# A change to a kernel

A Trainium2 kernel in Tile. Each change is traced through the code before it is run; then its result is given, and at the end why.

## The inputs

From the reference program:

~~~python
D_MODEL = 2048
BATCH = 1
SEQ = 512
DEPTH = 1
HEAD_DIM = 128
N_HEADS_A = D_MODEL // 256
N_KV_A = max(1, N_HEADS_A // 4)
N_HEADS_B = D_MODEL // 256
GRID_W = 64
NA_ROWS = 8
NA_COLS = 16
Q_BLOCK = 128
ROPE_THETA = 10000.0
ROPE_AXIS_DIM = HEAD_DIM // 2
D_FF = -(-(8 * D_MODEL) // (3 * 256)) * 256
NORM_EPS = 1e-6
IN_SPLITS = (
    N_HEADS_A * HEAD_DIM,
    N_KV_A * HEAD_DIM,
    N_KV_A * HEAD_DIM,
    N_HEADS_B * HEAD_DIM,
    N_HEADS_B * HEAD_DIM,
    N_HEADS_B * HEAD_DIM,
    D_MODEL,
    D_MODEL,
)
D_IN = sum(IN_SPLITS)
kernel_name = "hybrid_gqa_natten_gated_encoder_block"
_drawn_inputs = setup_inputs
def setup_inputs(seed: int = 0) -> dict:
    key = jax.random.key(seed)
    ks = jax.random.split(key, 20)
    f32 = jnp.float32
    D = D_MODEL
    def w(k, shape, fan_in):
        return jax.random.normal(k, shape, f32) * (fan_in ** -0.5)
    def gain(k, shape):
        return 1.0 + 0.05 * jax.random.normal(k, shape, f32)
    return {
        "x": jax.random.normal(ks[0], (BATCH, SEQ, D), f32),
        "c": jax.random.normal(ks[1], (BATCH, D), f32),
        "w_ada": w(ks[2], (DEPTH, D, 6 * D), D) * 0.5,
        "b_ada": 0.02 * jax.random.normal(ks[3], (DEPTH, 6 * D), f32),
        "norm1_w": gain(ks[4], (DEPTH, D)),
        "w_in": w(ks[5], (DEPTH, D, D_IN), D),
        "q_norm_w": gain(ks[6], (DEPTH, HEAD_DIM)),
        "k_norm_w": gain(ks[7], (DEPTH, HEAD_DIM)),
        "nat_rpb": 0.1 * jax.random.normal(ks[8], (DEPTH, N_HEADS_B, 2 * NA_ROWS - 1, 2 * NA_COLS - 1), f32),
        "w_oa": w(ks[9], (DEPTH, N_HEADS_A * HEAD_DIM, D), N_HEADS_A * HEAD_DIM),
        "w_ob": w(ks[10], (DEPTH, N_HEADS_B * HEAD_DIM, D), N_HEADS_B * HEAD_DIM),
        "w_out": w(ks[11], (DEPTH, D, D), D),
        "norm2_w": gain(ks[12], (DEPTH, D)),
        "w_ffn_gate": w(ks[13], (DEPTH, D, D_FF), D),
        "w_ffn_up": w(ks[14], (DEPTH, D, D_FF), D),
        "w_ffn_down": w(ks[15], (DEPTH, D_FF, D), D_FF),
        "final_w": gain(ks[16], (D,)),
    }
def setup_inputs(seed=0):
    import zlib
    import numpy as np
    out = dict(_drawn_inputs(seed))
    spreads = {}
    factors = {'b_ada': 3.074,
     'norm1_w': 8.0,
     'q_norm_w': 8.0,
     'k_norm_w': 8.0,
     'nat_rpb': 8.0,
     'norm2_w': 3.782}
    for name, (base, spread) in spreads.items():
        noise = np.random.default_rng([zlib.crc32(name.encode()), seed]).standard_normal(out[name].shape)
        drawn = base * np.exp(spread * noise) if base else spread * noise
        out[name] = __import__('jax').numpy.asarray(drawn.astype(out[name].dtype))
    for name, factor in factors.items():
        out[name] = (out[name] * factor).astype(out[name].dtype)
    return out
~~~

## The kernel

This version passes the check below. Parts that the changes do not touch are left out, as marked.

~~~python
import functools
import itertools
from contextlib import ExitStack
import numpy as np
import concourse.bass as bass
import concourse.tile as tile
from concourse import mybir
from concourse._compat import with_exitstack
from concourse.masks import make_identity
F32 = mybir.dt.float32
F32R = mybir.dt.float32r
AF = mybir.ActivationFunctionType
ALU = mybir.AluOpType
AX = mybir.AxisListType
P = 128
D = 2048
T = 512
NT = T // P
KT = D // P
HD = 128
GRID_W = 64
ROWS = T // GRID_W
WIN = 16
HALF = WIN // 2
DFF = 5632
FT = DFF // P
# ... lines 27 to 29 left out
QA, KA, VA, QB, KB, VB, GA, GB = 0, 1024, 1280, 1536, 2560, 3584, 4608, 6656
RPB_R, RPB_C = 2 * ROWS - 1, 2 * WIN - 1
TB_PAD = 240
TB_LEN = 945
TB_RUN = 720
# ... lines 35 to 43 left out
    col = (t % GRID_W).astype(np.float32)
# ... lines 45 to 65 left out
def encoder_block(ctx: ExitStack, tc, xp, c, vrows, w_mod, w_gmod, b_ada, w_in, q_norm_w, k_norm_w, tb,
                  w_oa, w_ob, w_out, w_gate, w_up, w_down, final_w, rope, wmask, out):
    nc = tc.nc
    V, S, G = nc.vector, nc.scalar, nc.gpsimd
    const = ctx.enter_context(tc.tile_pool(name="const", bufs=1))
    small = ctx.enter_context(tc.tile_pool(name="small", bufs=4))
    ps = ctx.enter_context(tc.tile_pool(name="ps", bufs=1, space=bass.MemoryType.PSUM))
    edge = ctx.enter_context(tc.tile_pool(name="edge", bufs=1, side="right"))
    edge.tile([P, 56], F32, name="edge")
    wp = tc.alloc_tile_pool(name="wp", bufs=3, side="right")
    io = tc.alloc_tile_pool(name="io", bufs=3, side="right")
    wbufs = {"raw": 4, "w": 3, "pad": 0, "at": 0}
    def wtile(tag):
        at = wbufs["at"]
        return wp.tile([P, 1024 + wbufs["pad"]], F32R, tag=tag, name=tag, bufs=wbufs["w"])[:, at:at + 1024]
    dram = ctx.enter_context(tc.tile_pool(name="dram", bufs=1, space=bass.MemoryType.DRAM))
    def bank(tag):
        return ps.tile([P, 512], F32, tag=tag, name=tag, bufs={"mm": 4, "S": 2, "T": 1, "Y": 1}[tag])
# ... lines 84 to 90 left out
    def split(hi, lo, src, eng=V):
        ins = S.activation(hi, src, AF.Copy)
        if wbufs.get("pin"):
            tc.keep_in_program_order(ins)
        eng.tensor_sub(lo, src, hi)
    def pair(pool, tag, width, bufs):
        return (pool.tile([P, width], F32R, tag=tag + "h", name=tag + "h", bufs=bufs),
                pool.tile([P, width], F32R, tag=tag + "l", name=tag + "l", bufs=bufs))
    def mm3(o, lh, ll, rh, rl, start, stop, **kw):
        nc.tensor.matmul(o, lh, rh, start=start, stop=False, **kw)
        nc.tensor.matmul(o, lh, rl, start=False, stop=False, **kw)
        nc.tensor.matmul(o, ll, rh, start=False, stop=stop, **kw)
    def unit(w, k0, nk, c0, ncol, buf=()):
        pool, tag, bufs = buf or (wp, "raw", wbufs["raw"])
        raw = pool.tile([P, 1024], F32, tag=tag, name=tag, bufs=bufs)
# ... lines 106 to 108 left out
    def wsplit(w, k0, nk, c0, ncol, eng=V):
        raw, _ = unit(w, k0, nk, c0, ncol)
        hi, lo = wtile("whi"), wtile("wlo")
        split(hi[:, :nk * ncol], lo[:, :nk * ncol], raw, eng)
        v = lambda t: t[:, :nk * ncol].rearrange("p (k n) -> p k n", k=nk)
        return v(hi), v(lo)
    def raw_tile(name):
        return wp.tile([P, 1024], F32, tag="raw", name=name, bufs=wbufs["raw"])
    bg = []
    later = []
    between = []
# ... lines 120 to 122 left out
    def pump():
# ... lines 124 to 131 left out
    def form1(ws, c0, g, xs, banks, evac, eng=V):
        nk = 8 // g
        n = len(xs)
        for k0 in range(0, n, nk):
            m = min(nk, n - k0)
            for w, bs in zip(ws, banks):
                hi, lo = wsplit(w, k0, m, c0, g * P, eng)
                for kk in range(m):
                    xh, xl = xs[k0 + kk]
                    for j in range(g):
                        sl = slice(j * P, (j + 1) * P)
# ... lines 143 to 148 left out
    def form2(w, c0, xs, evac, r0=0, eng=V, tiles=range(NT), tags=("mm",) * NT):
        n = len(xs)
        banks = {i: bank(t) for i, t in zip(tiles, tags)}
        for k0 in range(0, n, 2):
            m = min(2, n - k0)
            hi, lo = wsplit(w, r0 + k0, m, c0, 512, eng)
            for kk in range(m):
                xh, xl = xs[k0 + kk]
                for i in tiles:
                    sl = slice(i * P, (i + 1) * P)
                    mm3(banks[i], xh[:, sl], xl[:, sl], hi[:, kk], lo[:, kk], k0 + kk == 0, k0 + kk == n - 1)
            step()
            pump()
        for i in tiles:
            evac(i, banks[i])
# ... lines 164 to 177 left out
    def square(src, acc):
        junk = io.tile([P, 512], F32, tag="io", name="junk")
        return S.activation(junk, src, AF.Square, accum_out=acc)
    def row_rstd(acc):
        ssq = small.tile([P, 1], F32, tag="ssq", name="ssq")
        V.reduce_sum(ssq, acc, axis=AX.X)
# ... lines 184 to 189 left out
    pin = tc.keep_in_program_order
# ... lines 191 to 200 left out
    vrow = io.tile([P, 512], F32, tag="io", name="vrow")[:112, :P]
# ... lines 202 to 224 left out
        V.tensor_scalar(b_s, b_s, 1.0, None, op0=ALU.add)
    abuf = []
    def gate_sums(g, q, acc):
        G.memset(acc, 0.0)
        col = (2 + 3 * g) * D + q * 512
        nc.sync.dma_start(acc[0:1, :], b_ada[:, col:col + 512])
        for k0 in range(0, KT, 2):
            _, r3 = unit(w_gmod, k0, 2, g * D + q * 512, 512, abuf)
            for e in range(2):
                tc.keep_in_program_order(V.scalar_tensor_tensor(
                    acc, r3[:, e], cact[:, k0 + e:k0 + e + 1], acc, op0=ALU.mult, op1=ALU.add))
            yield
    def gate_row(dst, q, acc, tag):
        hi, lo = (io.tile([P, 512], F32R, tag="io", name="ada_s") for _ in range(2))
        split(hi, lo, acc)
        y = bank(tag)
        nc.tensor.matmul(y, ones_r, hi, start=True, stop=False)
        nc.tensor.matmul(y, ones_r, lo, start=False, stop=True)
        o = io.tile([P, 512], F32, tag="io", name="ada_o")
        S.activation(o[0:1, :], y[0:1, :], AF.Copy)
        nc.sync.dma_start(dst[q], o[0:1, :])
    def gate1(q):
        acc = io.tile([P, 512], F32, tag="acc", name="acc", bufs=2)
# ... lines 248 to 252 left out
    def ada_mod(m, k, cb, to, pool, tag, bufs, mine=lambda ins: ins):
        s, b_s, nw, t, b_t = to
        y = small.tile([P, 2, 2], F32, tag="mod", name="mod")
        for j in range(2):
            r0 = (2 * m + 1 - j) * D + k * P
            for e in range(2):
                es = slice(e * 1024, (e + 1) * 1024)
                raw = pool.tile([P, 1024], F32, tag=tag, name="araw", bufs=bufs)
# ... lines 261 to 296 left out
        for _ in range(n):
# ... lines 298 to 315 left out
    def h_tile(k):
# ... lines 317 to 321 left out
        at = dict(scale=s1[:, k:k + 1], bias=t1[:, k:k + 1])
        S.activation(h[:, :T], tp, AF.Identity, **at)
        hf = io.tile([P, T], F32, tag="io", name="hf")
# ... lines 325 to 327 left out
    def kv_w(k, n):
        hi, lo = wsplit(w_in, k, n, KA, 512)
        wkv.update({k + e: (hi[:, e], lo[:, e]) for e in range(n)})
    def kv_mm(k):
        for i in range(NT):
            sl = slice(i * P, (i + 1) * P)
# ... lines 334 to 338 left out
    def block(c0, b, i, ws, ks, a0, k):
        sl = slice(i * P, (i + 1) * P)
# ... lines 341 to 346 left out
    def group_w(c0, a0, k):
        ws = {}
        for k0 in range(a0, k + 1, 2):
            m = min(2, k + 1 - k0)
            hi, lo = wsplit(w_in, k0, m, c0, 512)
# ... lines 352 to 356 left out
    kqw = [wtile(t) for t in ("whi", "wlo")]
# ... lines 358 to 360 left out
    A, B = (QA, GA), (GA + 512, GA + 1024, GA + 1536)
# ... lines 362 to 374 left out
    for m, (ks, work, sums, tiles) in enumerate(stages):
        ahead = []
        if m == 1:
            c0, a0, k = B[0], 0, 1
            ws = group_w(c0, a0, k)
# ... lines 380 to 387 left out
        for groups, a0, k in work:
            for c0 in groups:
                if m == 0:
                    ws = {0: wq} if c0 == QA else group_w(c0, a0, k)
                elif not (ahead and n == 0):
                    ws = group_w(c0, a0, k)
                for i in range(4):
# ... lines 395 to 400 left out
                    acc = accs[c0][i]
# ... lines 402 to 420 left out
    def gates(dst, base, j0, j1, eng=V):
# ... lines 422 to 431 left out
            junk = io.tile([P, 512], F32, tag="io", name="junk")[:, :HD]
            S.activation(junk, src[:, h * HD:(h + 1) * HD], AF.Square, accum_out=acc[:, h:h + 1])
    def norm_rope(src, nh, i, r, w, dst):
# ... lines 435 to 438 left out
        for h in range(nh):
            hs = slice(h * HD, (h + 1) * HD)
# ... lines 441 to 448 left out
        hi, lo = (d.rearrange("p (h t) -> p h t", h=nh)[:, :, i * P:(i + 1) * P] for d in dst)
# ... lines 450 to 453 left out
        for i, src in enumerate(srcs):
# ... lines 455 to 477 left out
    def softmax(pool, src, scale, w, bufs=2):
        mx = small.tile([P, 1], F32, tag="mx", name="mx")
        V.reduce_max(mx, src, axis=AX.X)
# ... lines 481 to 483 left out
        S.activation(e, src, AF.Exp, bias=mx, scale=scale, accum_out=sm)
        rs = small.tile([P, 1], F32, tag="rs", name="rs")
        V.reciprocal(rs, sm)
        if w == T:
            S.activation(e, e, AF.Copy, scale=rs)
        else:
            V.tensor_scalar(e, e, rs, None, op0=ALU.mult)
        return e
    def att_a(h, q, j, kv):
        kh, kl = (t[:, kv * T:(kv + 1) * T] for t in kT)
        vs = slice(kv * HD, (kv + 1) * HD)
        pts = []
        for i in range(NT):
            if i % 2 == 0:
                pts.append(pair(p_a, "pt", 2 * T, 3))
            sl = slice(j * T + i * P, j * T + (i + 1) * P)
            sc = bank("S")
            mm3(sc, q[0][:, sl], q[1][:, sl], kh, kl, True, True)
            e = softmax(p_a, sc, SCALE, T)
            tp = bank("T")
            for k in range(NT):
                nc.tensor.transpose(tp[:, k * P:(k + 1) * P], e[:, k * P:(k + 1) * P], ident)
            hi, lo = (t.rearrange("p (k q) -> p k q", k=NT)[:, :, i % 2 * P:(i % 2 + 1) * P] for t in pts[-1])
            split(hi, lo, tp.rearrange("p (k q) -> p k q", k=NT))
        yb = bank("Y")
        for n, pt in enumerate(pts):
            ys = yb[:, n * 256:(n + 1) * 256]
            for k in range(NT):
                ks = slice(k * 256, (k + 1) * 256)
                mm3(ys, vA[k][0][:, vs], vA[k][1][:, vs], pt[0][:, ks], pt[1][:, ks], k == 0, k == NT - 1)
# ... lines 514 to 516 left out
    q = pair(p_a, "q", 4 * T, 1)
    for i, r in enumerate(rstds(q1, 4)):
        between.extend((None, functools.partial(norm_rope, q1[i], 4, i, r, nw["q"], q)))
# ... lines 520 to 524 left out
    g1_d = [dram.tile([1, 512], F32, name=f"g1d{q}") for q in range(4)]
    g2_d = [dram.tile([1, 512], F32, name=f"g2d{q}") for q in range(4)]
    p_ar = tc.alloc_tile_pool(name="p_ar", bufs=1, side="right")
    abuf[:] = [p_ar, "araw", 2]
    bg.extend(ada_mod(1, k, cb, (s2, b_sc2, n2, t2, b_sh2), *abuf) for k in range(KT))
    bg.extend(gate1(q) for q in range(4))
    gates(sg_b, GB, 4, 12)
    p_b = tc.alloc_tile_pool(name="p_b", bufs=1, side="right")
    msk = p_b.tile([P, 7 * P], F32, name="msk")
    nc.sync.dma_start(msk, wmask)
    KR = [(0, 2), (0, 3), (1, 4), (2, 4)]
    MS = [3 * P, 0, 0, 5 * P]
    def bias_of(h):
        raw = p_b.tile([P, 768], F32, tag="braw", name="braw", bufs=1)[:, :TB_RUN]
        for cc in range(WIN):
            o = (WIN - 1 - cc) * RPB_R
            nc.sync.dma_start(raw[cc * ROWS:(cc + 1) * ROWS, :], tb[h * ROWS:(h + 1) * ROWS, o:o + TB_RUN])
        bm = p_b.tile([P, 7 * P], F32, tag="bm", name="bm", bufs=2)
        r3 = raw.rearrange("p (c r) -> p c r", r=RPB_R)
        for o, b0, nb in ((0, 0, 3), (3, 1, 2), (5, 0, 2)):
            sl = slice(o * P, (o + nb) * P)
            G.tensor_add(bm[:, sl].rearrange("p (c r) -> p c r", r=ROWS),
                         r3[:, b0 * WIN:(b0 + nb) * WIN, :ROWS],
                         msk[:, sl].rearrange("p (c r) -> p c r", r=ROWS))
        return bm
    def att_b(h, q, k, v, vs):
        bm = bias_of(h)
        pt = [t.rearrange("p (k q) -> p k q", k=NT) for t in pair(p_b, "pt", NT * T, 1)]
        for i in range(NT):
            sl = slice(i * P, (i + 1) * P)
            k0, k1 = KR[i]
            w = (k1 - k0) * P
            sc = bank("S")
            ks = slice(k0 * P, k1 * P)
            mm3(sc[:, :w], q[0][:, sl], q[1][:, sl], k[0][:, ks], k[1][:, ks], True, True)
            s = p_b.tile([P, 384], F32, tag="sb", name="sb", bufs=2)[:, :w]
            V.scalar_tensor_tensor(s, sc[:, :w], SCALE, bm[:, MS[i]:MS[i] + w], op0=ALU.mult, op1=ALU.add)
            e = softmax(p_b, s, 1.0, w, 3)
            tp = bank("T")
            for j in range(k1 - k0):
                nc.tensor.transpose(tp[:, j * P:(j + 1) * P], e[:, j * P:(j + 1) * P], ident)
            split(pt[0][:, k0:k1, sl], pt[1][:, k0:k1, sl], tp[:, :w].rearrange("p (k q) -> p k q", q=P))
        yb = bank("Y")
        qr = {0: (0, 2), 1: (0, 3), 2: (1, 4), 3: (2, 4)}
        for n, kk in enumerate((1, 2, 0, 3)):
            a, b = qr[kk]
            qs = slice(a * P, b * P)
            mm3(yb[:, qs], v[kk][0][:, vs], v[kk][1][:, vs], pt[0][:, kk, qs], pt[1][:, kk, qs],
                n == 0, n == NT - 1, skip_group_check=True)
        keep_y(8 + h, yb)
        pump()
    for half in range(2):
        v = [pair(p_b, "v", 512, NT) for _ in range(NT)]
        form2(w_in, VB + half * 512, hT, lambda i, b: split(*v[i], b))
        for hp in range(2):
            h0 = half * 4 + hp * 2
            qk = [pair(p_b, "qk", T, 6) for _ in range(4)]
            form1([w_in], QB + h0 * HD, 2, hT, [[bank("mm"), bank("mm")]], lambda w, j, b: split(*qk[j], b))
            form1([w_in], KB + h0 * HD, 2, hT, [[bank("mm"), bank("mm")]], lambda w, j, b: split(*qk[2 + j], b))
            for j in range(2):
                att_b(h0 + j, qk[j], qk[2 + j], v, slice((hp * 2 + j) * HD, (hp * 2 + j + 1) * HD))
    p_b.release()
    p_y = tc.alloc_tile_pool(name="p_y", bufs=1, side="right")
    yT = [pair(p_y, f"y{k}", T, 1) for k in range(KT)]
    for h in range(KT):
        yr = p_y.tile([P, T], F32, tag="yr", name="yr", bufs=2)
        nc.sync.dma_start(yr, y_d[h])
        split(*yT[h], yr)
    gates(sg_b, GB, 12, KT)
    p_cb.release()
    p_h.release()
    gpool = tc.alloc_tile_pool(name="gpool", bufs=1, side="left")
    gate = gpool.tile([P, D], F32, name="gate1")
    p_m = tc.alloc_tile_pool(name="p_m", bufs=1, side="left")
    mT = [pair(p_m, f"m{k}", T, 1) for k in range(KT)]
    def gated(src, dst):
        def evac(w, j, b):
            g = io.tile([P, T], F32, tag="io", name="g")
            nc.sync.dma_start(g, src[j])
            S.activation(g, g, AF.Sigmoid)
            o = p_y.tile([P, T], F32, tag="o", name="o", bufs=4)
            V.tensor_mul(o, g, b)
            dst.append(o)
        return evac
    for j in range(0, KT, 2):
        ma, mb = [], []
        form1([w_oa], j * P, 2, yT[:8], [[bank("mm"), bank("mm")]], gated(sg_a[j:], ma))
        form1([w_ob], j * P, 2, yT[8:], [[bank("mm"), bank("mm")]], gated(sg_b[j:], mb))
        for e in range(2):
            V.tensor_add(ma[e], ma[e], mb[e])
            split(*mT[j + e], ma[e])
    x2_d = dram.tile([P, NT, D], F32, name="x2d")
    sqp = [small.tile([P, 2, 4], F32, tag=f"sq{n}", name=f"sq{n}", bufs=1) for n in range(2)]
    sq2 = [sqp[i // 2][:, i % 2] for i in range(NT)]
    x2, n3, p_r, p_z = [], [], None, None
    def switch():
        nonlocal wp, io, p_r, p_z
        while bg:
            pump()
        p_y.release()
        abuf.clear()
        p_ar.release()
        io.release()
        wp.release()
        wp = tc.alloc_tile_pool(name="wf", bufs=1, side="right", reuse_waits="tile")
        io = tc.alloc_tile_pool(name="io2", bufs=3, side="right", reuse_waits="tile")
        wbufs.update(raw=5, w=5, pad=64)
        p_z = tc.alloc_tile_pool(name="p_z", bufs=1, side="right", reuse_waits="tile")
# ... lines 633 to 644 stand in the diff
            o = io.tile([P, 512], F32, tag="io", name="ro")
            V.tensor_mul(o, b, g[:, cs])
            eng.tensor_add(x2[i][:, cs], x2[i][:, cs], o)
            if ssq:
                square(x2[i][:, cs], ssq[i][:, cc:cc + 1])
            if keep is not None:
                nc.sync.dma_start(keep[:, i, cs], x2[i][:, cs])
        return evac
    OTHER = ("S", "S", "T", "Y")
    for cc in range(3):
        form2(w_out, cc * 512, mT, residual(cc, gate, sq2, G, x2_d), tags=OTHER if cc % 2 else ("mm",) * NT)
    ORDER = (1, 2, 3, 5, 6, 7, 4)
    HALVES = ((1,), (2, 3), (5, 6), (7, 4)), ((1,), (2, 4), (5, 6), (7, 3))
    BANK = {1: "mm", 2: "mm", 3: "mm", 5: "mm", 6: "S", 7: "S", 4: "Y"}
    def form_pool(name, side):
        return tc.alloc_tile_pool(name=name, bufs=1, side=side, reuse_waits="tile")
    def half(t, n=2):
        return t.rearrange("p (a q n) -> p a q n", q=2, n=256) if n == 2 else t.rearrange("p (q n) -> p q n", q=2)
    def split7(parts, tiles, kinds):
        d = {}
        for (src, views), (hi, lo), rs in zip(parts, tiles, kinds):
            split(hi, lo, src)
# ... lines 667 to 673 stand in the diff
            rt.append((raw, r3[:, :, :256], r3[:, :, 256:]))
        (_, b11, b12), (r1, b21, b22) = rt
        ta = wp.tile([P, 1024], F32, tag="ta", name="ta", bufs=2)
        tb = wp.tile([P, 1024], F32, tag="tb", name="tb", bufs=1)
        t1, t2_ = (half(ta)[:, a] for a in range(2))
        t3, t4 = (half(tb)[:, a] for a in range(2))
# ... lines 680 to 686 stand in the diff
        g0 = [t[:, :512].rearrange("p (q n) -> p q n", q=2) for t in hl[0]]
        return split7(((b11, (lambda t: t,)), (r1, (col(0), col(1))), (ta, (blk(0), blk(1))), (tb, (blk(0), blk(1)))),
                      [g0] + hl[1:], HALVES[0])
    def group7(wsrc, xs, order, dst):
        bk = {r: bank(BANK[r]) for r in ORDER}
        for n, s in enumerate(order):
            w = wsrc(s)
            for r in ORDER:
                (wh, wl), (xh, xl) = w[r], xs[s][r]
                for q in range(2):
                    for c in range(2):
                        o = bk[r][:, c * 256:(c + 1) * 256]
                        cs = slice(c * P, (c + 1) * P)
                        first, last = n == 0 and q == 0 and c == 0, n == len(order) - 1 and q == 1
                        mm3(o, wh[:, q, cs], wl[:, q, cs], xh[:, q], xl[:, q], first, last, skip_group_check=True)
        p = {r: b.rearrange("p (c n) -> p c n", c=2) for r, b in bk.items()}
        (d11, d12), (d21, d22) = dst
        with tc.high_priority():
            p1 = io.tile([P, 512], F32, tag="io", name="p1").rearrange("p (c n) -> p c n", c=2)
            S.activation(p1, p[1], AF.Copy)
            V.tensor_add(d11, p[2], p1)
            V.tensor_add(d21, p[6], p1)
            V.tensor_add(d12, p[5], d21)
            V.tensor_add(d12, p[3], d12)
            V.tensor_add(d21, p[7], d21)
            V.tensor_add(d22, p[5], d21)
            V.tensor_sub(d21, d21, p[4])
    SU = KT // 4
    FU = FT // 4
    turn = itertools.cycle("SST")
    blk = lambda t: t.rearrange("p (q n) -> p q n", q=2)
    hx = {s: {} for s in range(SU)}
    eo = {}
    def h2_half(s, t, e, tiles):
        eo[s, t] = e
        for a in range(2):
            tp = bank(next(turn))
            for q in range(2):
                k = 4 * s + 2 * a + q
                for i in range(2 * t, 2 * t + 2):
                    src = n3[i][:, (k - 12) * P:(k - 11) * P] if k >= 12 else x2[i][:, k * P:(k + 1) * P]
                    nc.tensor.transpose(tp[:, q * 256 + i % 2 * P:q * 256 + i % 2 * P + P], src, ident)
            for q in range(2):
                k = 4 * s + 2 * a + q
                dst, src = e[:, a * 512 + q * 256:a * 512 + (q + 1) * 256], tp[:, q * 256:(q + 1) * 256]
                if q:
                    V.tensor_scalar(dst, src, s2[:, k:k + 1], t2[:, k:k + 1], op0=ALU.mult, op1=ALU.add)
                else:
                    S.activation(dst, src, AF.Identity, scale=s2[:, k:k + 1], bias=t2[:, k:k + 1])
        for a, r, (hi, lo) in zip(range(2), ((1, 2), ("21", 4))[t], tiles):
            split(hi, lo, e[:, a * 512:(a + 1) * 512])
            hx[s][r] = (blk(hi), blk(lo))
    def normed(n):
        ssq = small.tile([P, 2], F32, tag="ssq2", name="ssq2")
        V.reduce_sum(ssq, sqp[n], axis=AX.X)
        r = rsqrt_mean(ssq, D, 2)
        for c0, c1 in ((0, 512), (512, 1536), (1536, D)):
            for j in range(2):
                i = 2 * n + j
                src = x2[i][:, c0:c1]
                dst = n3[i] if c1 == D else src
                if j:
                    S.activation(dst, src, AF.Copy, scale=r[:, j:j + 1])
                else:
                    V.tensor_scalar(dst, src, r[:, j:j + 1], None, op0=ALU.mult)
    def two(pool, tag):
        return [pool.tile([P, 512], F32R, tag=tag + t, name=tag + t) for t in "hl"]
    def last_group(pr):
        form2(w_out, 3 * 512, mT, lambda i, b: residual(3, gate, sq2, V if i % 2 else G, x2_d)(i, b), tiles=pr,
              tags=("mm", "mm") if pr[0] else ("S", "S"))
        normed(pr[0] // 2)
    def early(s):
        e = p_z.tile([P, 1024], F32, tag="ze", name="ze") if s == 0 else raw_tile("eo")
        h2_half(s, 0, e, [two(p_z, f"z{s}{a}") for a in range(2)])
    last_group((0, 1))
    wu = {}
    def w_units(s):
        wbufs["at"] = 16
        for e in range(2):
            wu[s, e] = wsplit(w_gate, 4 * s + 2 * e, 2, 0, 512)
    between.extend((None, None, None, None, lambda: early(0), None, None, lambda: (w_units(0), early(1))))
    last_group((2, 3))
    p_m.release()
    gpool.release()
    f_a = form_pool("f_a", "left")
    fb = {}
    xt2 = {(s, n): [f_a.tile([P, 1024], F32R, tag=f"x{s}{n}{t}", name=f"x{s}{n}{t}") for t in "hl"]
           for s in range(SU - 1) for n in (2, 3) if (s, n) != (2, 3)}
    def s_forms(s):
        e0, e1 = eo.pop((s, 0)), eo.pop((s, 1))
        a11, a12, a21, a22 = e0[:, :512], e0[:, 512:], e1[:, :512], e1[:, 512:]
        sa = wp.tile([P, 1024], F32, tag="ta", name="sa", bufs=2)
        sb = wp.tile([P, 1024], F32, tag="tb", name="sb", bufs=1)
        V.tensor_add(sa[:, :512], a21, a22)
        V.tensor_sub(sa[:, 512:], sa[:, :512], a11)
        G.tensor_sub(sb[:, :512], a11, a21)
        G.tensor_sub(sb[:, 512:], a12, sa[:, 512:])
        for n, src, rs in ((2, sa, (5, 6)), (3, sb, (7, 3))):
            if (s, n) not in xt2:
                xt2[s, n] = [(f_a if s < SU - 1 else fb[0]).tile([P, 1024], F32R, tag=f"x{s}{n}{t}", name=f"x{s}{n}{t}")
                             for t in "hl"]
            hi, lo = xt2[s, n]
            split(hi, lo, src)
            for j, r in enumerate(rs):
                hx[s][r] = (blk(hi[:, j * 512:(j + 1) * 512]), blk(lo[:, j * 512:(j + 1) * 512]))
    banks = [bank("mm") for _ in range(4)]
    def classical(s, t, part=(0, 1)):
        for f2 in part:
            for e in range(2):
                hi, lo = wu[s, e]
                xh, xl = hx[s][((1, 2), ("21", 4))[t][e]]
                for q in range(2):
                    for f in (2 * f2, 2 * f2 + 1):
                        fs = slice(f * P, (f + 1) * P)
                        first, last = (s, e, q, t) == (0, 0, 0, 0), (s, e, q) == (SU - 1, 1, 1)
                        mm3(banks[f][:, t * 256:(t + 1) * 256], hi[:, q, fs], lo[:, q, fs], xh[:, q], xl[:, q],
                            first, last, skip_group_check=True)
    def p21(s):
        if s < 2:
            t = f_a.tile([P, 1024], F32R, tag=f"x23{'hl'[s]}", name=f"p21{s}")
            return t[:, :512], t[:, 512:]
        at, wbufs["at"] = wbufs["at"], 0
        t = [wtile(t)[:, :512] for t in ("whi", "wlo")]
        wbufs["at"] = at
        return t
    def second(s):
        b = two(f_a, f"x{s}b") if s < SU - 1 else fb[1]
        h2_half(s, 1, raw_tile("eo"), [p21(s), b])
    def both(s):
        h2_half(s, 0, raw_tile("eo"), [two(f_a, f"x{s}{a}") for a in range(2)])
        if s == SU - 1:
            t = p_z.tile([P, 1024], F32R, tag="ze", name="z3")
            fb[1] = t[:, :512], t[:, 512:]
        second(s)
    w_units(1)
    classical(0, 0)
    classical(1, 0, (0,))
    second(0)
    classical(1, 0, (1,))
    second(1)
    classical(0, 1)
    s_forms(0)
    both(2)
    classical(1, 1)
    s_forms(1)
    w_units(2)
    both(3)
    p_r.release()
    fb[0] = form_pool("f_b", "right")
    classical(2, 0)
    classical(2, 1)
    w_units(3)
    classical(3, 0)
    classical(3, 1)
    s_forms(2)
    s_forms(3)
    ff_d = [dram.tile([P, 2048], F32, name=f"ffd{n}") for n in range(FU)]
    c_p = form_pool("c", "right")
# ... lines 845 to 863 stand in the diff
        for w in (w_gate, w_up):
            wbufs["at"] = next(offsets)
            c, v = c_tile()
            cs.append(c)
            if n == 0 and w is w_gate:
                for f in range(4):
# ... lines 870 to 878 stand in the diff
        if n < FU - 1:
# ... lines 880 to 974 stand in the diff
            b = bank("mm")
# ... lines 976 to 984 stand in the diff
                S.activation(col(cc), col(cc), AF.Copy, scale=r)
            else:
                V.tensor_scalar(col(cc), col(cc), r, None, op0=ALU.mult)
        for e in range(2):
            (nc.scalar if e else nc.sync).dma_start(out[i * P:(i + 1) * P, e * 1024:(e + 1) * 1024], y[e])
    p_fl.release()
    p_f.release()
    p_c.release()
    io.release()
    wp.release()
def kernel(x, c, w_ada, b_ada, norm1_w, w_in, q_norm_w, k_norm_w, nat_rpb, w_oa, w_ob, w_out, norm2_w,
           w_ffn_gate, w_ffn_up, w_ffn_down, final_w):
    import concourse.bacc as bacc
    from concourse.bass_utils import run_bass_kernel_spmd
    f = np.ascontiguousarray
    nh = nat_rpb.shape[1]
    flat = np.asarray(nat_rpb)[0].transpose(0, 2, 1).reshape(nh, -1)
    tb = np.zeros((nh, ROWS, TB_LEN), nat_rpb.dtype)
    for r in range(ROWS):
        tb[:, r, TB_PAD - 7 + r:TB_PAD - 7 + r + RPB_R * RPB_C] = flat
    tb = tb.reshape(nh * ROWS, TB_LEN)
    sh1, sc1, gm1, sh2, sc2, gm2 = np.split(np.asarray(w_ada[0]), 6, axis=1)
    b = np.asarray(b_ada)
    vrows = np.concatenate([np.asarray(a).reshape(-1, P) for a in (c, norm1_w, norm2_w, b[:, 0:2 * D], b[:, 3 * D:5 * D])])
    arrays = {
        "xp": token_order(np.asarray(x)[0]), "c": f(c), "vrows": vrows, "w_mod": f(np.concatenate([m.T for m in (sh1, sc1, sh2, sc2)])), "w_gmod": f(np.concatenate([gm1, gm2], axis=1)),
        "b_ada": f(b_ada),
        "w_in": f(w_in[0]), "q_norm_w": f(q_norm_w), "k_norm_w": f(k_norm_w), "tb": tb,
        "w_oa": f(w_oa[0]), "w_ob": f(w_ob[0]), "w_out": f(w_out[0]),
        "w_gate": f(w_ffn_gate[0]), "w_up": f(w_ffn_up[0]), "w_down": f(w_ffn_down[0]), "final_w": f(final_w),
        "rope": rope_tables(), "wmask": window_masks(),
    }
    nc = bacc.Bacc("TRN2", target_bir_lowering=False, num_devices=1, dynamic_dma_scratch_size=1024)
    aps = {n: nc.dram_tensor(f"in_{n}", a.shape, mybir.dt.from_np(a.dtype), kind="ExternalInput").ap()
           for n, a in arrays.items()}
    out = nc.dram_tensor("out_0", (T, D), F32, kind="ExternalOutput").ap()
    with tile.TileContext(nc) as tc:
        encoder_block(tc, **aps, out=out)
    r = run_bass_kernel_spmd(nc, [{f"in_{n}": a for n, a in arrays.items()}], core_ids=[0])
    return grid_order(np.asarray(r.results[0]["out_0"]))[None]
~~~

## The check

Each version is built for the chip and then run in the instruction-level simulator with its race detector on. The run must end, and the outputs must be finite and agree with the reference within bounds. A version can fail by a data race, a semaphore race, a deadlock, NaN or inf, wrong values, a read of memory that it has not written, or a refusal by the build. The simulator fills memory that was never written with NaN and refuses most reads of bytes that still belong to an earlier tile. Tile gives a tile its slot at its first write; tiles of one tag take their slots in the order in which the code first writes them, while other ready work may be reordered; a deadlock over slots is found when the kernel is built.

## Change 1, to the kernel above

~~~diff
--- before.py
+++ after.py
@@ -633,12 +633,27 @@
         p_r = tc.alloc_tile_pool(name="p_r", bufs=1, side="right", reuse_waits="tile")
         x2.extend(p_r.tile([P, D], F32, tag=f"x{i}", name=f"x{i}") for i in range(NT))
         n3.extend(p_r.tile([P, 512], F32, tag=f"n{i}", name=f"n{i}") for i in range(NT))
+        bg.append(gate2())
     def load_x():
         rows(gate, g1_d)
         for i in range(NT):
             nc.sync.dma_start(x2[i], xp[i * P:(i + 1) * P, :])
     between.extend((None, switch))
     between.extend((load_x,))
+    between.extend((pump,) * 12)
+    def gate2():
+        abuf[:] = [wp, "ta", 2]
+        acc = wp.tile([P, 1024], F32, tag="tb", name="acc2", bufs=1)
+        acc = [acc[:, e * 512:(e + 1) * 512] for e in range(2)]
+        for q in range(4):
+            for n, _ in enumerate(gate_sums(1, q, acc[q % 2])):
+                if q and n == 2:
+                    gate_row(g2_d, q - 1, acc[(q - 1) % 2], "mm" if q < 3 else "Y")
+                yield
+        yield
+        yield
+        gate_row(g2_d, 3, acc[1], "Y")
+        yield
     def residual(cc, g, ssq, eng, keep=None):
         cs = slice(cc * 512, (cc + 1) * 512)
         def evac(i, b):
@@ -667,7 +682,7 @@
             for r, v in zip(rs, views):
                 d[r] = (v(hi), v(lo))
         return d
-    def wforms(w, k0, c0):
+    def wforms(w, k0, c0, plus=False):
         rt = []
         for a in range(2):
             raw, r3 = unit(w, k0 + 2 * a, 2, c0, 512)
@@ -680,7 +695,7 @@
         V.tensor_sub(t1, b12, b11)
         V.tensor_sub(t2_, b22, t1)
         V.tensor_sub(t3, b22, b12)
-        V.tensor_sub(t4, t2_, b21)
+        V.tensor_sub(t4, *((b21, t2_) if plus else (t2_, b21)))
         hl = [[wtile(t) for t in ("whi", "wlo")] for _ in range(4)]
         col = lambda e: lambda t: t.rearrange("p (q n) -> p q n", q=2)[:, :, e * 256:(e + 1) * 256]
         blk = lambda e: lambda t: half(t)[:, e]
@@ -845,19 +860,47 @@
     def c_tile():
         c = c_p.tile([P, 2048], F32, tag="c", name="c", bufs=3)
         return c, c.rearrange("p (a t q n) -> p a t q n", a=2, t=2, q=2)
-    pair0 = []
-    def first_pair(s):
-        if s == SU - 1:
-            wbufs["at"] = 0
-            raw = raw_tile("ffr")
-            nc.sync.dma_start(raw, ff_d[0][:, :1024])
-            pair0.extend((wtile("whi"), wtile("wlo")))
-            split(*pair0, raw)
+    xs_d = {}
+    pieces = []
+    def x_forms(n, get):
+        def out(j, *srcs):
+            at, wbufs["at"] = wbufs["at"], 0
+            hl = [wtile(t)[:, :512 * len(srcs)] for t in ("whi", "wlo")]
+            wbufs["at"] = at
+            for m, src in enumerate(srcs):
+                split(*(t[:, m * 512:(m + 1) * 512] for t in hl), src)
+            xs_d[n, j] = [dram.tile([P, 512 * len(srcs)], F32, name=f"xs{n}{j}{t}") for t in "hl"]
+            for d, t in zip(xs_d[n, j], hl):
+                nc.sync.dma_start(d, t.bitcast(F32))
+        a11, a21, a12, a22 = (get()[:, m * 512:(m + 1) * 512] for m in range(4))
+        out(0, a11, a12)
+        yield
+        out(1, a22)
+        V.tensor_add(a22, a21, a22)
+        V.tensor_sub(a21, a11, a21)
+        yield
+        V.tensor_sub(a11, a22, a11)
+        out(2, a22, a11)
+        yield
+        V.tensor_sub(a12, a12, a11)
+        out(3, a21, a12)
+        yield
+    def piece():
+        while pieces:
+            try:
+                return next(pieces[0])
+            except StopIteration:
+                pieces.pop(0)
     def gated_out(n, cs):
         for a in range(2):
             sl = slice(a * 1024, (a + 1) * 1024)
             V.tensor_mul(cs[1][:, sl], cs[1][:, sl], cs[0][:, sl])
-        nc.sync.dma_start(ff_d[n], cs[1])
+        if n in UNITS[0][1:]:
+            pieces.append(x_forms(n, lambda: cs[1]))
+        else:
+            nc.sync.dma_start(ff_d[n], cs[1])
+    UNITS = (0, 1, 2, 3, 4), (5, 6, 7, 8, 9)
+    PLAIN = 0, 5, 8
     offsets = itertools.cycle((13, 19, 22, 16))
     for n in range(FU):
         cs = []
@@ -870,9 +913,7 @@
                     S.activation(v[:, f // 2, :, f % 2], banks[f].rearrange("p (t n) -> p t n", t=2), AF.Silu)
                 continue
             dst = (v[:, 0, 0], v[:, 1, 0]), (v[:, 0, 1], v[:, 1, 1])
-            src = lambda s: wforms(w, 4 * s, n * 512)
-            if n == FU - 1 and w is w_up:
-                src = lambda s: (wforms(w, 4 * s, n * 512), first_pair(s))[0]
+            src = lambda s: (wforms(w, 4 * s, n * 512), s % 2 and piece())[0]
             group7(src, hx, range(SU), dst)
             if w is w_gate:
                 S.activation(c, c, AF.Silu)
@@ -880,95 +921,189 @@
             gated_out(n, cs)
     f_a.release()
     p_f = form_pool("p_f", "left")
-    p_c = p_fl = g2 = None
+    p_fl = p_c = None
     last_c = cs
+    slots = {}
+    def add_slot(pool, n, pad, widths):
+        if pad:
+            pool.tile([P, pad], F32, name=f"pad{n}")
+        slots[n] = [[functools.partial(pool.tile, [P, w], tag=f"s{n}{j}{t}") for t in "hl"] for j, w in enumerate(widths)]
+        for j in slots[n]:
+            for t in j:
+                t(dtype=F32R, name=t.keywords["tag"])
+    S_SLOT = 1024, 512, 1024, 1024
+    def in_slot(n, j, dtype=F32R, name=None):
+        return [t(dtype=dtype, name=name or t.keywords["tag"]) for t in slots[n][j]]
     def end_gate():
-        nonlocal x2, g2, p_c, p_fl
+        nonlocal p_c, p_fl
         gated_out(FU - 1, last_c)
         c_p.release()
         fb[0].release()
         p_z.release()
         p_c = form_pool("p_c", "right")
-        x2 = [p_c.tile([P, D], F32, name=f"xr{i}") for i in range(NT)]
-        g2 = p_c.tile([P, D], F32, name="g2")
         p_fl = form_pool("p_fl", "left")
-        abuf[:] = [wp, "ta", 2]
-        acc = wp.tile([P, 1024], F32, tag="tb", name="acc2", bufs=1)
-        acc2.extend(acc[:, q % 2 * 512:(q % 2 + 1) * 512] for q in range(4))
-        bg.extend(gate_sums(1, q, acc2[q]) for q in range(4))
-    acc2 = []
-    def gate2(q):
-        gate_row(g2_d, q, acc2[q], "mm")
-        nc.sync.dma_start(g2[:, q * 512:(q + 1) * 512], g2_d[q].partition_broadcast(P).rearrange("p o d -> p (o d)"))
-    def merge(c, i):
-        cs = slice(c * 1024, (c + 1) * 1024)
-        t = wp.tile([P, 1024], F32, tag="ta", name="xs", bufs=2)
-        nc.sync.dma_start(t, x2_d[:, i, cs])
-        V.tensor_mul(x2[i][:, cs], x2[i][:, cs], g2[:, cs])
-        V.tensor_add(x2[i][:, cs], x2[i][:, cs], t)
-    class Tokens:
-        def __init__(self, t):
-            self.t = t
-        def __getitem__(self, ix):
-            t, c = divmod(ix[1].start // P, 2)
-            return self.t[:, t, c * P:(c + 1) * P]
-    class FF:
-        def __init__(self, u0, n):
-            self.u0, self.n, self.pairs = u0, n, {}
-        def __len__(self):
-            return 4 * self.n
-        def pair(self, j):
-            if j not in self.pairs and j == self.u0 == 0:
-                self.pairs[0] = pair0
-            if j not in self.pairs:
-                n, a = divmod(j, 2)
-                raw = raw_tile("ffr")
-                nc.sync.dma_start(raw, ff_d[self.u0 + n][:, a * 1024:(a + 1) * 1024])
-                pool, tag = (p_f, f"f{j}") if j < 9 and self.n > 1 else (p_fl, f"l{j}")
-                hl = [pool.tile([P, 1024], F32R, tag=tag + t, name=tag + t) for t in "hl"]
-                split(*hl, raw)
-                self.pairs[j] = hl
-            return self.pairs[j]
-        def __getitem__(self, k):
-            j, q = divmod(k, 2)
-            return tuple(Tokens(half(t)[:, :, q]) for t in self.pair(j))
+    def cd_tile():
+        return p_c.tile([P, 2048], F32, tag="cd", name="cd", bufs=1)
+    class Unit:
+        def __init__(self, n, slot):
+            self.n, self.slot, self.x = n, slot, None
+        def load(self):
+            if self.n in PLAIN:
+                self.x = []
+                for a in range(2):
+                    raw = raw_tile("ffr")
+                    nc.sync.dma_start(raw, ff_d[self.n][:, a * 1024:(a + 1) * 1024])
+                    hl = in_slot(self.slot, a if self.slot == 0 else 2 * a)
+                    split(*hl, raw)
+                    self.x.append([t.rearrange("p (t q n) -> p t q n", t=2, q=2) for t in hl])
+            else:
+                self.x = {}
+                for j, rs in enumerate(((1, 2), (4,), (5, 6), (7, 3))):
+                    hl = in_slot(self.slot, j)
+                    for t, d in zip(hl, xs_d[self.n, j]):
+                        nc.sync.dma_start(t.bitcast(F32), d)
+                    for m, r in enumerate(rs):
+                        self.x[r] = [blk(t[:, m * 512:(m + 1) * 512]) for t in hl]
+        def matmuls(self, cg, bk, begun, last):
+            cols = cg * 512
+            if self.n in PLAIN:
+                ws = [wsplit(w_down, 4 * self.n + 2 * a, 2, cols, 512) for a in range(2)]
+                for t, e, r in ((0, 0, 2), (0, 1, 3), (1, 1, "T"), (1, 0, 4)):
+                    for a, q, c in itertools.product(range(2), repeat=3):
+                        x = [v[:, t, q, c * P:(c + 1) * P] for v in self.x[a]]
+                        w = [v[:, q, e * 256:(e + 1) * 256] for v in ws[a]]
+                        mm3(bk[r][:, c * 256:(c + 1) * 256], *x, *w, r not in begun, r == "T" and last[r] is self and a == q == 1,
+                            skip_group_check=True)
+                        begun.add(r)
+            else:
+                w = wforms(w_down, 4 * self.n, cols, True)
+                for r in ORDER:
+                    for q, c in itertools.product(range(2), repeat=2):
+                        x = [v[:, q, c * P:(c + 1) * P] for v in self.x[r]]
+                        mm3(bk[r][:, c * 256:(c + 1) * 256], *x, *(v[:, q] for v in w[r]), r not in begun,
+                            last[r] is self and q == 1, skip_group_check=True)
+                        begun.add(r)
+    def down_group(units, cg, dst, after):
+        bk = {r: bank(BANK[r]) for r in ORDER}
+        bk["T"] = bank("T")
+        begun = set()
+        last = {r: units[-1] for r in ORDER}
+        last["T"] = [u for u in units if u.n in PLAIN][-1]
+        for m, u in enumerate(units):
+            if u.x is None:
+                u.load()
+            u.matmuls(cg, bk, begun, last)
+            after(m)
+        p = {r: b.rearrange("p (c n) -> p c n", c=2) for r, b in bk.items()}
+        with tc.high_priority():
+            c = dst()
+            cv = c.rearrange("p (i n) -> p i n", i=NT)
+            (d11, d12), (d21, d22) = ([cv[:, 2 * t:2 * t + 2, e * 256:(e + 1) * 256] for e in range(2)] for t in range(2))
+            p1 = io.tile([P, 512], F32, tag="io", name="p1").rearrange("p (c n) -> p c n", c=2)
+            S.activation(p1, p[1], AF.Copy)
+            V.tensor_add(d11, p[2], p1)
+            V.tensor_add(d21, p[6], p1)
+            V.tensor_add(d12, p[5], d21)
+            V.tensor_add(d12, p[3], d12)
+            V.tensor_add(d21, p[7], d21)
+            V.tensor_add(d22, p[5], d21)
+            V.tensor_add(d22, p["T"], d22)
+            V.tensor_add(d21, p[4], d21)
+        return c
+    part_d = [dram.tile([P, 2048], F32, name=f"part{q}") for q in range(4)]
+    x3_d = [dram.tile([P, 2048], F32, name=f"x3{q}") for q in range(3)]
+    add_slot(p_f, 0, 13, (1024, 1024))
+    add_slot(p_f, 1, 6, S_SLOT)
+    add_slot(p_f, 2, 3, S_SLOT)
+    units = [Unit(n, m) for m, n in enumerate(UNITS[0])]
+    def first_unit(m):
+        if m == 0:
+            end_gate()
+            add_slot(p_fl, 3, 58, S_SLOT)
+            add_slot(p_fl, 4, 3, S_SLOT)
+    def next_forms(n):
+        def get():
+            c = cd_tile()
+            nc.sync.dma_start(c, ff_d[n])
+            return c
+        pieces.append(x_forms(n, get))
+    wbufs["at"] = 0
+    forms = iter(n for n in UNITS[1] if n not in PLAIN)
+    for cg in range(4):
+        if cg:
+            next_forms(next(forms))
+        c = down_group(units, cg, cd_tile, (lambda m: (m > 0 and piece(), m == 2 and piece())) if cg else first_unit)
+        nc.sync.dma_start(part_d[cg], c)
+    units = [Unit(n, (0, 1, 2, 3, 4)[m]) for m, n in enumerate(UNITS[1])]
     f0 = 40
     wl = {}
-    fw = []
-    def last_w(j):
+    fw, g2, xl10 = [], [], []
+    x3 = {}
+    def last_w(j, slot, part):
         cc, k = divmod(j, 2)
         raw, _ = unit(w_down, f0 + 2 * k, 2, cc * 512, 512)
-        wl[cc, k] = [p_f.tile([P, 1024], F32R, tag=f"f{j}{t}", name=f"lw{j}{t}") for t in "hl"]
+        wl[cc, k] = in_slot(slot, part)
         split(*wl[cc, k], raw)
+    def last_x():
+        for a in range(2):
+            raw = raw_tile("ffr")
+            nc.sync.dma_start(raw, ff_d[FU - 1][:, a * 1024:(a + 1) * 1024])
+            hl = in_slot(0, a)
+            split(*hl, raw)
+            xl10.append([t.rearrange("p (t q n) -> p t q n", t=2, q=2) for t in hl])
+    def g2_load():
+        for j, w in enumerate(in_slot(3, 3, F32)):
+            for e in range(2):
+                q = 2 * j + e
+                nc.sync.dma_start(w[:, e * 512:(e + 1) * 512], g2_d[q].partition_broadcast(P).rearrange("p o d -> p (o d)"))
+                g2.append(w[:, e * 512:(e + 1) * 512])
     def load_fw():
-        for j, t in enumerate("hl"):
-            w = p_f.tile([P, 1024], F32, tag=f"f8{t}", name=f"fw{j}")
+        for j, w in enumerate(in_slot(4, 0, F32)):
             nc.sync.dma_start(w, final_w[j * 1024:(j + 1) * 1024].partition_broadcast(P))
-            fw.append(w)
-    def pin(on):
-        wbufs["pin"] = on
-    chunks = [FF(0, 5), FF(5, 5), FF(10, 1)]
-    hooks = {
-        (0, 0): {1: end_gate, 3: lambda: pin(False)},
-        (0, 1): {2: lambda: gate2(0), 9: lambda: gate2(1)},
-        (0, 3): {1: lambda: gate2(2), 2: lambda: chunks[1].pair(0), 4: lambda: chunks[1].pair(1), 6: lambda: gate2(3)},
-        (1, 0): {1 + 2 * i: functools.partial(merge, 0, i) for i in range(NT)},
-        (1, 1): {1 + 2 * i: functools.partial(merge, 1, i) for i in range(NT)},
-        (1, 2): {1: lambda: chunks[2].pair(0), 3: lambda: chunks[2].pair(1)},
-        (1, 3): {1 + j: functools.partial(last_w, j) for j in range(8)} | {9: load_fw},
-    }
-    pin(True)
-    for n, xs in enumerate(chunks[:2]):
-        for cc in range(4):
-            between.extend(hooks.get((n, cc), {}).get(u) for u in range(10))
-            cs = slice(cc * 512, (cc + 1) * 512)
-            first = lambda i, b: S.activation(x2[i][:, cs], b, AF.Copy)
-            tags = OTHER if cc % 2 else ("mm",) * NT if n or cc else ("T", "mm", "mm", "mm")
-            form2(w_down, cc * 512, xs, first if n == 0 else residual(cc, g2, None, G), r0=20 * n, tags=tags)
-    xs = [chunks[2][k] for k in range(4)]
+            fw.extend((w[:, :512], w[:, 512:]))
+    def x3_load(keys, places):
+        for (i, cc), t in zip(keys, places):
+            x3[i, cc] = t
+            nc.sync.dma_start(t, x3_d[cc][:, i * 512:(i + 1) * 512])
+    quarters = lambda ts: [t[:, e * 512:(e + 1) * 512] for t in ts for e in range(2)]
+    x3_keys = [(i, cc) for i in range(NT) for cc in range(3)]
+    def freed(m):
+        if m == 0:
+            last_x()
+        elif m in (1, 2):
+            for j, part in enumerate((0, 2, 3)):
+                last_w(3 * (m - 1) + j, m, part)
+            x3_load(x3_keys[2 * (m - 1):2 * m], in_slot(m, 1, F32))
+        elif m == 3:
+            for j, part in enumerate((0, 2)):
+                last_w(6 + j, 3, part)
+            x3_load(x3_keys[4:6], in_slot(3, 1, F32))
+    for cg in range(4):
+        if cg == 1:
+            g2_load()
+        c = down_group(units, cg, cd_tile, freed if cg == 3 else lambda m: None)
+        if cg == 0:
+            gq = io.tile([P, 512], F32, tag="io", name="gq")
+            nc.sync.dma_start(gq, g2_d[0].partition_broadcast(P).rearrange("p o d -> p (o d)"))
+        else:
+            gq = g2[cg]
+        for h in range(2):
+            hs = slice(h * 1024, (h + 1) * 1024)
+            c2 = c[:, hs].rearrange("p (i n) -> p i n", i=2)
+            ra, rx = raw_tile("ra"), raw_tile("rx")
+            nc.sync.dma_start(ra, part_d[cg][:, hs])
+            nc.sync.dma_start(rx.rearrange("p (i n) -> p i n", i=2), x2_d[:, 2 * h:2 * h + 2, cg * 512:(cg + 1) * 512])
+            V.tensor_add(c[:, hs], c[:, hs], ra)
+            V.tensor_mul(c2, c2, gq.unsqueeze(1).to_broadcast([P, 2, 512]))
+            (G if cg < 3 else V).tensor_add(c[:, hs], c[:, hs], rx)
+        if cg < 3:
+            nc.sync.dma_start(x3_d[cg], c)
+    load_fw()
+    x3_load(x3_keys[6:], quarters(in_slot(4, 2, F32)) + quarters(in_slot(4, 3, F32)))
+    x3.update({(i, 3): c[:, i * 512:(i + 1) * 512] for i in range(NT)})
     sq3 = [small.tile([P, 4], F32, tag=f"sq3{i}", name=f"sq3{i}", bufs=1) for i in range(NT)]
     for i in range(NT):
-        sl = slice(i * P, (i + 1) * P)
+        t, ts = i // 2, slice(i % 2 * P, (i % 2 + 1) * P)
         y = [raw_tile("yo") for _ in range(2)]
         col = lambda cc: y[cc // 2][:, cc % 2 * 512:(cc % 2 + 1) * 512]
         for cc in range(4):
@@ -976,9 +1111,12 @@
             for k in range(4):
                 hi, lo = wl[cc, k // 2]
                 ks = slice(k % 2 * 512, (k % 2 + 1) * 512)
-                mm3(b, xs[k][0][:, sl], xs[k][1][:, sl], hi[:, ks], lo[:, ks], k == 0, k == 3)
-            residual(cc, g2, sq3, V)(i, b)
-            V.tensor_mul(col(cc), x2[i][:, cc * 512:(cc + 1) * 512], fw[cc // 2][:, cc % 2 * 512:(cc % 2 + 1) * 512])
+                mm3(b, *(v[:, t, k % 2, ts] for v in xl10[k // 2]), hi[:, ks], lo[:, ks], k == 0, k == 3)
+            o = io.tile([P, 512], F32, tag="io", name="ro")
+            V.tensor_mul(o, b, g2[cc])
+            V.tensor_add(x3[i, cc], x3[i, cc], o)
+            square(x3[i, cc], sq3[i][:, cc:cc + 1])
+            V.tensor_mul(col(cc), x3[i, cc], fw[cc])
         r = row_rstd(sq3[i])
         for cc in range(4):
             if cc % 2:
~~~

### Trace

1. Hunks in order.
- `switch` appends `gate2()` to `bg`. Twelve `pump` entries join `between`. `gate2` uses `wp` tags "ta" and "tb", `io`, banks "mm" and "Y", and `g2_d`.
- `wforms` gets `plus`, which flips the sign of t4.
- `first_pair` goes. `x_forms`, `piece`, `xs_d` and `UNITS` come, with staging through whi/wlo.
- The down projection becomes `Unit`/`down_group` on eight banks, with slots in `p_f`/`p_fl`, tag "cd" in `p_c`, and DRAM `part_d` and `x3_d`.
- The tail reads `xl10`, `wl`, `x3`, `g2` and `fw` from reused slots.

2. Are the seven products right for the down projection? The gate layout is (a, t, q, n), so 512-column pieces 0..3 are A11, A21, A12, A22, as unpacked. `V.tensor_add(a22, a21, a22)` gives S1 and `V.tensor_sub(a21, a11, a21)` gives S3. `V.tensor_sub(a11, a22, a11)` gives S2 and `V.tensor_sub(a12, a12, a11)` gives S4. `out(0, a11, a12)` and `out(1, a22)` read before those writes. Outputs 2 and 3 carry (S1, S2) and (S3, S4), loaded as (5, 6) and (7, 3). These match `s_forms`.

3. Sign of product 4: with `plus`, t4 = b21 - t2, and the evacuation has `V.tensor_add(d21, p[4], d21)`. The negation cancels. A plain unit adds C11 to bank 2, C12 to 3, C22 to "T" and C21 to 4. Each of these banks enters exactly one output: d11 takes 2, d12 takes 3, d22 takes "T", d21 takes 4. No plain sum leaks into a shared product.

4. PSUM flags. Unit 0 (or 5) is plain, so banks 2, 3, T and 4 start there. `r not in begun` is true only for the first `mm3` of a bank. The c = 1 columns then meet cleared bits and overwrite, as the Trainium skill's PSUM page states for a write without `first_mm`. Banks 1, 5, 6 and 7 start in the second unit. The counts are four mm (1, 2, 3, 5), two S (6, 7), one Y and one T, eight in all. The last unit (4 or 9) is not plain and closes every r. T closes in unit 0 of the first half and unit 8 of the second, at a = q = 1 for both c.

5. When do the forms exist? `n in UNITS[0][1:]` sends units 1..4 to `pieces`; the others go to `ff_d`. For n = 1 the four nexts run in n = 2 at s = 1, 3 of gate and of up. With three "c" slots, n = 2 takes the third and the first, and n = 3 gate wants the one held by `cs[1]` of n = 1, whose last piece is already issued. Unit 4 ends in n = 5. So xs_d[1..4] exist before the down projection.

6. In it, cg = 1, 2, 3 form units 6, 7 and 9. Piece calls fall at m = 1, at m = 2 (twice), at m = 3 and at m = 4: four pieces, then exhaustion. The "cd" tile (bufs 1) of the forms is finished before `dst()` asks for the next, and the previous result only awaits its store to `part_d`. No circle.

7. Slots in the second half. Unit 8 sits in slot 3 and is plain, so it uses parts 0 and 2 only. `g2_load` writes part 3 at cg = 1, after the last cg of unit 3, and nothing rewrites it. `freed(1)` and `freed(2)` fill parts 0, 2, 3 with weights 0..5 and part 1 with x3 keys 0..3. `freed(3)` puts weights 6, 7 in parts 0, 2 and keys 4, 5 in part 1. Slot 4 takes `fw` in part 0 and the last six keys in parts 2 and 3. All eight `wl` and all twelve x3 pieces are written; column group 3 comes from `c`. x3_d[2] is stored at cg = 2, before its first load.

8. Layout of the merge. `cv` has i = 2t + c. Half h covers i = 2h and 2h + 1, matching `x2_d[:, 2 * h:2 * h + 2, ...]`. `gq` broadcasts over i. GpSimd touches only SBUF here. Product, part and residual each enter once.

9. Space. Slots 0, 1, 2 are 16 + 28 + 28 = 72 KiB, `p_fl` is 56 and `p_c` is 8: 136 KiB. Before, they were 72 + 24 + 40 = 136. The pads add 83 words plus rounding, about 0.4 KiB. The constants are not all printed, so no full total can be formed; the growth is small.

10. `gate2` timing. If `pump` advances one yield, `switch` runs at iteration 1 of the first `form2` and next 11 falls at its iteration 7. There `gate_row(..., "mm")` asks for a fifth mm bank before the evacuation. Its "ada_o" would precede "ro" in tag "io", while "ro" is what frees a bank. Is that a circle over slots? With one next per call it would be, and next 27 ("Y" at the end of cc = 1) repeats it. The bank choice fits a later placement: mm while cc = 1 holds the others, Y while cc = 2 holds mm. The body of `pump`, lines 124 to 131, is left out, so its rate and its use of `later` cannot be read. This stays open.

11. `gate2` operands: acc[q % 2] is cleared for q = 2 after `gate_row` 0 read it, since that ran at q = 1, n = 2. "tb" is held until the last `gate_row`, which comes before `s_forms` at the planned rate. `g2_d` is complete long before `g2_load`.

12. DMA through `t.bitcast(F32)` moves 4-byte words with no cast, so HWDGE is legal, and the values stored were already split into f32r. Each x load reads the DRAM tile that the store wrote, and Tile tracks both.

13. Weighing. Algebra, flags, slot reuse and DRAM hand-overs close. The riskiest new access in the printed lines is g2 in slot 3 part 3, closed by unit 8 using `2 * a` parts only. The one open fault is a slot deadlock around `gate_row`, resting on unprinted `pump` lines. The forecast leans to a pass, with deadlock as the main alternative.

Verdict before the run: it passes the check (chance of passing: 62 in 100).

### Result

The version deadlocked.

~~~text
DeadlockException: Deadlock detected!
Tile mm_9575 (needed by I-9576, InstMatmult from kernel.py::241) is waiting for a slot of tag 'mm' (without tag= or offset=, a tile's tag is its name) of pool 'ps' (bufs=4); all of that tag's slots are held by mm_9246, mm_9247, mm_9248, mm_9249.
Tile ta_9811 (needed by I-9812, InstDMACopy from kernel.py::107) is waiting for a slot of tag 'ta' (without tag= or offset=, a tile's tag is its name) of pool 'wf' (bufs=2); all of that tag's slots are held by ta_9773, ta_9807.
Tile whi_10137 (needed by I-10139, InstActivation from kernel.py::92) is waiting for a slot of tag 'whi' (without tag= or offset=, a tile's tag is its name) of pool 'wf' (bufs=5); all of that tag's slots are held by whi_10001, whi_10035, whi_10069, whi_10103, whi_9967.
Tile raw_10297 (needed by I-10298, InstDMACopy from kernel.py::107) is waiting for a slot of tag 'raw' (without tag= or offset=, a tile's tag is its name) of pool 'wf' (bufs=5); all of that tag's slots are held by raw_10135, raw_10165, raw_10195, raw_10261, raw_10279.
If the tiles on a line above must be live at the same time, raise bufs= for their tag or give some of them another tag.
  line 1159, in kernel: with tile.TileContext(nc) as tc:
~~~

## Trying a fix

Step 10: `mm_9575` is `gate_row`'s `y` at next 11; `mm_9246` to `mm_9249` are cc = 0's banks. Next 27 repeats it on "Y". `n == 4` moves both past the evacuations. Separately, `get()` inside the generator makes four "cd" tiles, needed together, for one slot.

~~~diff
--- before.py
+++ after.py
@@ -648,5 +648,5 @@
         for q in range(4):
             for n, _ in enumerate(gate_sums(1, q, acc[q % 2])):
-                if q and n == 2:
+                if q and n == 4:
                     gate_row(g2_d, q - 1, acc[(q - 1) % 2], "mm" if q < 3 else "Y")
                 yield
@@ -873,5 +873,6 @@
             for d, t in zip(xs_d[n, j], hl):
                 nc.sync.dma_start(d, t.bitcast(F32))
-        a11, a21, a12, a22 = (get()[:, m * 512:(m + 1) * 512] for m in range(4))
+        src = get()
+        a11, a21, a12, a22 = (src[:, m * 512:(m + 1) * 512] for m in range(4))
         out(0, a11, a12)
         yield
~~~

At the rate step 10 counts, the rows fall at nexts 13, 21 and 29: iterations 8 and 12 inside cc = 1, where "mm" drains, and 17 inside cc = 2, where "Y" drains. `acc[0]` is still read before next 17 clears it. Calling `get()` once leaves one "cd" tile per unit, released before `dst()` writes. The patch adds no space. A fault in the never-reached down projection remains the risk. Chance of passing: 77 in 100.

The patched version passed the check.

The run confirms a version with both edits, though not on a chip. The patch cures the bank circle by moving each of the first three rows two generator steps later. Their placement rests on one yield per `pump` and one entry of `between` per `step()`; both are inferred, since the bodies of `pump` and `step` are left out. Neither hunk was run alone. "makes four "cd" tiles" holds for units 6, 7 and 9; for units 1 to 4 `get()` returns one existing "c" tile.

## Why change 1 failed

The deciding rule is Tile's, stated with the check: tiles of one tag are first written in code order. So in tag "io" the "ro" of `residual`, which frees a bank, cannot pass the earlier `ada_o`, which waits for one. Before the change the hooks ran `gate_row` only at `cc` 1 and 3, where `form2` held `OTHER` and "mm" was free. For "cd" the rule is plainer: tiles needed together cannot share one slot.

On a chip. The build stops while the instructions are being ordered, so no program exists and nothing reaches a chip.

The trace in hindsight. Step 10 found the circle, then set it aside because "The bank choice fits a later placement", an intention read from the tags. Its count needed one step per `pump`, and the printed pieces agree with that rate without proving it: at it the last `gate_row(g2_d, 3, acc[1], "Y")`, at step 35, falls in iteration 7 of `cc = 2`, where "Y" is free. Step 13 should have ranked the deadlock first.

Step 6 is also false where it finds no circle. `(get()[:, m * 512:(m + 1) * 512] for m in range(4))` calls `get` four times, and for units 6, 7 and 9 each call makes a new "cd" tile with `bufs=1`, while `a11` is still read after `a22` is needed. That second slot deadlock, read from the code, was never run alone; the patched version removes it with `src = get()`. So "The one open fault" in step 13 is false too: there were two.

To carry over. When background work that takes a PSUM bank is pumped inside a loop holding banks until its evacuation, count the pumps to each request and compare its tag with the banks held on that trip. A request that finds no free bank is a deadlock only if what frees one must wait behind it, as "ro" does here. When a helper allocates a tile, count how many of its tiles must be live at the same time, those from calls inside a generator expression included, and compare that with `bufs`.
